# A change to a kernel

A Trainium2 kernel in Tile. Each change is traced through the code before it is run; then its result is given, and at the end why.

## The inputs

From the reference program:

~~~python
D_MODEL = 1024
BATCH = 1
SEQ = 512
DEPTH = 1
DEC_BATCH = 8
DEC_SEQ = 1
PAST_LEN = 2048
PAGE_SIZE = 128
HEAD_DIM = 64
ROPE_DIM = HEAD_DIM // 4
ROPE_THETA = 500000.0
DSWA_GROUPS = ((128, 1), (512, 4), (2048, 16))
HEADS_PER_GROUP = 4
N_GROUPS = len(DSWA_GROUPS)
A_HEADS = N_GROUPS * HEADS_PER_GROUP
A_QKV = A_HEADS * HEAD_DIM
A_OUT = HEADS_PER_GROUP * HEAD_DIM
BAND = 128
M_HEADS = 4
M_INNER = D_MODEL
M_DK = M_INNER // M_HEADS
M_DV = M_INNER // M_HEADS
CONV_W = 4
M_CHUNK = 64
D_FF = -(-(8 * D_MODEL) // (3 * 256)) * 256
PLE_DIM = 256
EPS = 1e-6
NEG = -1e30
OFF_AQ = 0
OFF_AK = OFF_AQ + A_QKV
OFF_AV = OFF_AK + A_QKV
OFF_MQ = OFF_AV + A_QKV
OFF_MK = OFF_MQ + M_INNER
OFF_MV = OFF_MK + M_INNER
OFF_MO = OFF_MV + M_INNER
OFF_MI = OFF_MO + M_INNER
OFF_MF = OFF_MI + M_HEADS
OFF_GA = OFF_MF + M_HEADS
OFF_GB = OFF_GA + D_MODEL
IN_COLS = OFF_GB + D_MODEL
kernel_name = 'dilated_swa_mlstm_hybrid_step'
~~~

The reference program's inputs, by name, type and shape:

~~~text
x_prompt: float32 [1, 512, 1024]
x_sample: float32 [8, 1, 1024]
cache_kv_w128: float32 [1, 8, 128, 2, 4, 64]
cache_kv_w512: float32 [1, 8, 512, 2, 4, 64]
cache_kv_w2048: float32 [1, 8, 2048, 2, 4, 64]
state_conv: float32 [1, 8, 3, 2048]
state_C: float32 [1, 8, 4, 256, 256]
state_n: float32 [1, 8, 4, 256]
state_m: float32 [1, 8, 4]
p_prompt: float32 [1, 1, 512, 256]
p_sample: float32 [1, 8, 1, 256]
norm_mix: float32 [1, 1024]
w_in: float32 [1, 1024, 8456]
conv_w: float32 [1, 4, 2048]
conv_b: float32 [1, 2048]
b_igate: float32 [1, 4]
b_fgate: float32 [1, 4]
mh_norm: float32 [1, 4, 256]
w_proj_a: float32 [1, 256, 1024]
w_proj_b: float32 [1, 1024, 1024]
w_out: float32 [1, 1024, 1024]
norm_ffn: float32 [1, 1024]
w_gate: float32 [1, 1024, 2816]
w_up: float32 [1, 1024, 2816]
w_down: float32 [1, 2816, 1024]
norm_ple: float32 [1, 1024]
w_ple_gate: float32 [1, 1024, 1024]
w_ple_proj: float32 [1, 256, 1024]
norm_final: float32 [1024]
~~~

## The kernel

This version passes the check below. Parts that the changes do not touch are left out, as marked.

~~~python
from contextlib import ExitStack
import numpy as np
import concourse.bass as bass
from concourse import mybir
F32 = mybir.dt.float32
F32R = mybir.dt.float32r
AF = mybir.ActivationFunctionType
ALU = mybir.AluOpType
AX = mybir.AxisListType
PSUM = bass.MemoryType.PSUM
DRAM = bass.MemoryType.DRAM
TP, TS = 512, 8
T = TP + TS
TH = T // 2
KD = 8
# ... lines 16 to 23 left out
def kernel_body(tc, a):
    nc = tc.nc
    with ExitStack() as ctx:
        const = ctx.enter_context(tc.tile_pool(name="const", bufs=1))
        sb = ctx.enter_context(tc.tile_pool(name="sb", bufs=1))
        psp = ctx.enter_context(tc.tile_pool(name="psp", bufs=1, space=PSUM))
        drp = ctx.enter_context(tc.tile_pool(name="drp", bufs=1, space=DRAM))
        ctx.enter_context(tc.manual_schedule())
        _body(nc, a, const, sb, psp, drp)
PAR = dict(SIDE=0.5, LIM=0.6, SLACK=0.3, THIN=1.2, BIAS=0.3, EVLIM=2.0)
class Clock:
    LAT = 0.12
    def __init__(self):
        self.t = dict(pe=0.0, act=0.0, dve=0.0, pool=0.0, sp=0.0, hw=0.0, dma=0.0)
        self.slot, self.count, self.wr, self.rd = {}, {}, {}, {}
        self.side, self.thin, self.table = 0.0, 0.0, None
    def key(self, ap):
        n = ap.tensor.name
        return self.slot.get(n, n)
    def new(self, tile, tag, bufs):
        i = self.count.get(tag, 0)
        self.count[tag] = i + 1
        self.slot[tile.tensor.name] = (tag, i % bufs)
        return tile
    def cost(self, eng, op, out, aps, args):
        n = max(x.free_size() for x in aps)
        if eng == "pe":
            n = out.free_size()
            if op == "transpose":
                return max(256, 2 * n) / 2400.0
            return (max(256, n) if aps[1].dtype == F32R else max(512, 4 * n)) / 2400.0 + 0.006
        psum = any(x.space == PSUM for x in aps)
        ones = sum(x.free_size() == 1 for x in aps)
        if eng == "act":
            c = (0.06 if psum else 0.1) + n * 0.000834 + 0.093 * ones
            fn = args[2] if op == "activation" else None
            if fn in (AF.Sqrt, AF.Silu, AF.Exp, AF.Tanh):
                s = AF.Exp if fn == AF.Tanh else fn
                if s != self.table:
                    c += 1.3
                self.table = s
            return c
        if eng == "dve":
            if op == "reciprocal":
                return 0.07 + n * 0.0064
            fast = op in ("tensor_copy", "tensor_scalar", "memset") and not psum
            return 0.06 + 0.06 * ones + n * (0.00052 if fast else 0.00104)
        per = dict(tensor_tensor=0.0021, tensor_scalar=0.0037,
                   tensor_copy=0.0035, memset=0.001)
        return 0.08 + n * per[op]
    def last(self, d, k, eng):
        return max((t for e, t in d.get(k, {}).items() if e != eng), default=0.0)
    def start(self, eng, outs, ins):
        s = self.t[eng]
        for x in ins:
            s = max(s, self.last(self.wr, self.key(x), eng))
        for x in outs:
            k = self.key(x)
            s = max(s, self.last(self.wr, k, eng), self.last(self.rd, k, eng))
        return s
    def mark(self, eng, outs, ins, end):
        for x in ins:
            self.rd.setdefault(self.key(x), {})[eng] = end
        for x in outs:
            self.wr.setdefault(self.key(x), {})[eng] = end
    def emit(self, eng, op, args, kw):
        aps = [x for x in list(args) + list(kw.values()) if hasattr(x, "tensor")]
        outs = [aps[0]]
        if "accum_out" in kw:
            outs.append(kw["accum_out"])
# ... lines 94 to 99 stand in the diff
            self.t["dma"] = max(self.t["dma"], self.t["hw"]) + args[0].nbytes() / 360e3
            self.mark("dma", outs, aps[1:], self.t["dma"] + 1.7)
            return
        end = s + self.cost(eng, op, aps[0], aps, args)
        self.t[eng] = end
        self.mark(eng, outs, aps[1:], end + self.LAT)
    def ready(self, x):
        return self.last(self.wr, self.key(x), None)
    def idle(self, tag, i, bufs):
        k = (tag, i % bufs)
        return max(self.last(self.wr, k, None), self.last(self.rd, k, None))
class Engine:
    def __init__(self, ck, name, e):
        self.ck, self.name, self.e = ck, name, e
    def __getattr__(self, op):
        fn = getattr(self.e, op)
        def call(*args, **kw):
            fn(*args, **kw)
            self.ck.emit(self.name, op, args, kw)
        return call
def _body(nc, a, const, sb, psp, drp):
    ck = Clock()
    V, S_, G_, PE, SP = (Engine(ck, n, e) for n, e in (
        ("dve", nc.vector), ("act", nc.scalar), ("pool", nc.gpsimd), ("pe", nc.tensor), ("sp", nc.sync)))
    NB = dict(raw=3, hi=3, lo=3, S=5, X=16, G=21, WK=4, OB=8, z=3, sw=1, zc=2, yc=2, y=4,
              P1=2, P2=2, cm=2, on=4, W0=2, W1=2, W2=2, W3=2, hm=2, sm=4, sm48=4,
              pp=2, b1=4)
    WIDTH = dict(W1=384, W2=256, W3=128, raw=512, hi=512, lo=512, zc=ZC, yc=ZC - 3)
    used = dict.fromkeys(("pp", "G", "WK", "b1", "z", "y", "zc", "yc", "S", "P1", "P2", "cm", "hm"), 0)
    def tl(tag, name, shape=None, dt=F32):
        w = WIDTH.get(tag, 520)
        if tag in used:
            used[tag] += 1
        return ck.new(sb.tile(list(shape or (128, w)), dt, name=name, tag=tag, bufs=NB[tag]), tag, NB[tag])
    def small(n, name):
        return tl("sm" if n <= 4 else "sm48", name, (128, n))
    def pair():
        used["pp"] += 1
        return ck.new(psp.tile([128, 2, 512], F32, name="pp", tag="pp", bufs=2), "pp", 2)
    def bank(shape=(128, 512)):
        used["b1"] += 1
        return ck.new(psp.tile(list(shape), F32, name="b1", tag="b1", bufs=4), "b1", 4)
    def f(x):
        return x.bitcast(F32)
    def p2(x):
        return x.rearrange("p (a b) -> p a b", a=2)
    def free(n, tag):
        used[tag] -= n
    SIDE, LIM, SLACK, THIN, BIAS, EVLIM = (PAR[k] for k in ("SIDE", "LIM", "SLACK", "THIN", "BIAS", "EVLIM"))
    def on(engs, *tiles, lim=None, **rooms):
        engs = engs.split()
        def ok():
            for tag, n in rooms.items():
                if used[tag] + n > NB[tag]:
                    return False
            now = ck.t["pe"]
            for tag, n in rooms.items():
                i = ck.count.get(tag, 0)
                if any(ck.idle(tag, i + j, NB[tag]) > now + SLACK for j in range(n)):
                    return False
            if engs[0] == "pe":
                if ck.side > SIDE:
                    return False
                t = now
            else:
                t = min(ck.t[e] for e in engs)
                if t > now + (LIM if lim is None else lim):
                    return False
                t = max(t, now) + 0.1
            return all(ck.ready(x) <= t for x in tiles)
        return ok
    def due(c):
        return c
    class Procs:
        def __init__(self):
            self.evs, self.live = [], []
        def spawn(self, gen, first=False):
            (self.evs if first else self.live).append([None, gen])
        def run(self):
            for q in (self.evs, self.live):
                for p in list(q):
                    while p[0] is None or p[0]():
                        try:
                            p[0] = next(p[1])
# ... lines 184 to 186 left out
    pr = Procs()
    idle = [0]
    def stall():
        t = ck.t["pe"]
        ck.side = 0.0
        feed()
        pr.run()
        if ck.t["pe"] == t:
            ck.t["pe"] += 0.1
            idle[0] += 1
            if idle[0] > 2000:
                dump()
        else:
            idle[0] = 0
    def dump():
        print(used, ck.t)
        for p in pr.evs + pr.live:
            g = p[1]
            t = []
            while g is not None and hasattr(g, "gi_frame") and g.gi_frame is not None:
                t.append((g.gi_code.co_name, g.gi_frame.f_lineno))
                g = g.gi_yieldfrom if g.gi_yieldfrom is not None else g.gi_frame.f_locals.get(".0")
            print(p[0], t)
        raise SystemExit
    def store(dst, src, then=None):
        def g():
            yield on("sp", src)
            SP.dma_start(dst, src)
            if then:
                then()
        pr.spawn(g())
    def pick(names, op, out, ins):
        def end(n):
            table, ck.table = ck.table, ck.table
            return ck.start(n, [out], ins) + ck.cost(n, op, out, [out] + ins, ()) + (BIAS if n == "dve" else 0.0)
        return min(names, key=end)
    ENG = dict(act=S_, dve=V, pool=G_)
    def copy(dst, src, names=("act", "dve")):
        n = pick(names, "tensor_copy", dst, [src])
        if n == "act":
            S_.copy(dst, src)
        else:
            ENG[n].tensor_copy(dst, src)
# ... lines 230 to 240 left out
    def square(dst, x):
        n = pick(("act", "pool"), "tensor_tensor", dst, [x])
        if n == "act":
            S_.activation(dst, x, AF.Square)
        else:
            G_.tensor_tensor(dst, x, x, op=ALU.mult)
    def split(hi, lo, src, scale=None):
        if scale is None:
            copy(hi, src)
            sub(lo, src, f(hi))
            return
        if pick(("act", "dve"), "tensor_scalar", hi, [src]) == "act":
            S_.activation(hi, src, AF.Copy, scale=scale)
        else:
            V.tensor_scalar(hi, src, scale, None, op0=ALU.mult)
        stt(lo, src, scale, f(hi), ALU.mult, ALU.subtract)
    def hl(src, tag, name, scale=None, w=520):
        hi = tl(tag, name + "h", (128, w), F32R)
        lo = tl(tag, name + "l", (128, w), F32R)
        split(hi, lo, src, scale)
        return hi, lo
    jobs, order = [], []
    order_pos = [0]
    copies = []
    for g, w in enumerate(WINS):
        for b in range(8):
            for r0 in range(0, w - 1, 256):
                copies.append((g, b, r0, min(w - 1, r0 + 256)))
    copies.reverse()
    def cache_copy():
# ... lines 271 to 278 stand in the diff
        return j
    def group(js):
        n = max(len(j["chunks"]) for j in js)
        for c in range(n):
            order.extend((j, c) for j in js if c < len(j["chunks"]))
    split_at, dma_at = [0], [0]
    raws, parts, kept = {}, {}, {}
    def dma_chunk():
        c = dma_at[0]
        j, ci = order[c]
        src, _, n = j["chunks"][ci]
        dma_at[0] += 1
        if j["keep"] and (j["keep"], ci) in kept:
            return
        if j["keep"]:
            kept[j["keep"], ci] = None
        raw = tl("raw", "raw", (128, 4, 128))
        SP.dma_start(raw[:, :n, :j["M"]], src)
        raws[c] = raw
    def split_chunk():
        c = split_at[0]
        j, ci = order[c]
        n, M, key = j["chunks"][ci][2], j["M"], j["keep"]
        split_at[0] += 1
        if c not in raws:
            parts[c] = kept[key, ci]
            return
        raw = raws.pop(c)[:, :n, :M]
        hi = tl(next(keeptags) if key else "hi", "whi", (128, 4, 128), F32R)
        lo = tl(next(keeptags) if key else "lo", "wlo", (128, 4, 128), F32R)
        split(hi[:, :n, :M], lo[:, :n, :M], raw)
        parts[c] = hi, lo
        if key:
            kept[key, ci] = hi, lo
    def feed(force=False):
        while split_at[0] < min(len(order), order_pos[0] + 3):
            while dma_at[0] < min(len(order), split_at[0] + 3):
                dma_chunk()
            if split_at[0] > order_pos[0] and split_at[0] in raws and not on("act dve", raws[split_at[0]])():
                break
            split_chunk()
        while dma_at[0] < min(len(order), split_at[0] + 3):
            dma_chunk()
    def have(r, k):
        return k in r if isinstance(r, dict) else k < len(r)
    def dense_to(end):
        for c in range(order_pos[0], end):
            order_pos[0] = c
            feed()
            j, ci = order[c]
            if j["i"] == 0:
                while used["pp"] >= 2:
# ... lines 331 to 333 left out
            src, k0, n = j["chunks"][ci]
            hi, lo = parts.pop(c)
            M, ps = j["M"], j["ps"]
            for kk in range(n):
# ... lines 338 to 340 left out
                pr.run()
                while not have(j["r"], k0 + kk):
                    stall()
                xh, xl = j["r"][k0 + kk]
                while max(ck.ready(x) for x in (hi, lo, xh, xl)) > ck.t["pe"]:
                    stall()
                s = ck.side
                for q, (w_, x_) in enumerate(((hi, xh), (hi, xl), (lo, xh))):
                    if q == 2:
                        feed()
                        pr.run()
                    for h in j["halves"]:
                        PE.matmul(ps[:M, h, :TH], w_[:, kk, :M], x_[:, h * TH:h * TH + TH],
# ... lines 354 to 361 stand in the diff
    def std(name, m):
        return [(a[name][m, hf], 4 * hf, 4) for hf in range(2)]
    xT = a["xT"]
    par = const.tile([128, 152], F32, name="par")
    gmix, gffn, gple, gfin = (par[:, 8 * i:8 * i + 8] for i in range(4))
    cw = par[:, 32:112].rearrange("p (m j) -> p m j", j=5)
# ... lines 368 to 373 left out
    eps_t = const.tile([128, 1], F32, name="eps_t")
# ... lines 375 to 378 left out
    flag = {}
    HS = [slice(h * TH, h * TH + TH) for h in range(2)]
    def norm(sq, name):
        yield on("pe", sq, b1=2)
        bk = [bank() for _ in range(2)]
        for h in range(2):
            PE.matmul(bk[h][:, :TH], ones, sq[:, HS[h]], start=True, stop=True)
        for h in range(2):
            S_.activation(rb[:, HS[h]], bk[h][:, :TH], AF.Sqrt, scale=1.0 / 1024, bias=eps_t)
# ... lines 388 to 390 left out
        flag[name] = True
# ... lines 392 to 396 left out
    def rows4(name, n=520):
        return tl("G", name, (4, n))
    drow = drp.tile([3, 4, 512], F32, name="drow")
    d24 = drp.tile([4, 24], F32, name="d24")
    s24b = const.tile([128, 4, 24], F32, name="s24b")
    ucol = const.tile([128, 4, 4], F32, name="ucol")
    def ev_gates(ps):
        yield on("act dve", ps, G=1)
# ... lines 405 to 410 stand in the diff
        V.tensor_scalar(gt, gt, gbias, None, op0=ALU.add)
        ig = gt[0:4]
        lf, fz, ab, ez, nz = (rows4(n) for n in ("lf", "fz", "ab", "ez", "nz"))
        bcs, uu, cm, mt, wkr = (rows4(n) for n in ("bcs", "uu", "cm", "mt", "wkr"))
        bcs, uu, cm, wkr = (t[:, :TP] for t in (bcs, uu, cm, wkr))
        V.tensor_copy(fz, gt[32:36])
# ... lines 417 to 419 left out
        S_.activation(ez, ab, AF.Exp, scale=-1.0)
# ... lines 421 to 444 left out
        V.tensor_tensor_scan(cm, uu, uu, 0.0, op0=ALU.max, op1=ALU.max)
        yield on("dve")
        V.tensor_tensor(mt[:, :TP], bcs, cm, op=ALU.add)
        ncl = const.tile([4, 1], F32, name="ncl")
        V.tensor_scalar(ncl, cm[:, 511:512], -1.0, None, op0=ALU.mult)
# ... lines 450 to 456 left out
        S_.activation(wkr, uu, AF.Exp, bias=ncl)
        S_.activation(s24[:, 0:8], lfm, AF.Exp)
        S_.activation(s24[:, 8:16], s24[:, 8:16], AF.Exp)
        S_.activation(s24[:, 16:24], mt[:, TP:], AF.Exp, scale=-1.0)
# ... lines 461 to 468 left out
        SP.dma_start(drow[0], cm)
# ... lines 470 to 474 left out
        free(11, "G")
# ... lines 476 to 478 left out
        flag["rows"] = True
    def ev_rope(kind, g, i):
        def gen(ps):
            yield on("dve", rope, ps, lim=EVLIM, z=1)
            z = tl("z", "z")
            sw = tl("sw", "sw")
            V.stream_shuffle(p2(sw), ps, SW)
            V.tensor_tensor(p2(z), ps, p2(rC), op=ALU.mult)
            free(1, "pp")
            yield on("dve pool", sw)
            mul(sw, sw, rS)
            yield on("dve pool", sw, z)
            add(z, z, sw)
            yield on("act dve", z, G=2)
            hi, lo = (tl("G", "qk"[kind] + x, (128, TP), F32R) for x in "hl")
            if g == 0:
                split(hi, lo, z[:, :TP])
            else:
                split(*(t.rearrange("p (r j) -> p r j", r=4) for t in (hi, lo)),
# ... lines 498 to 505 left out
    def ev_va(g, i):
        def gen(ps):
            yield on("act dve", ps, lim=EVLIM, z=1)
# ... lines 509 to 514 left out
            yield on("pe", z, cst, b1=1, G=1)
            v = tl("G", "v", (128, 4, 128))
# ... lines 517 to 532 left out
    def load_wkb(h):
        yield lambda: "rows" in flag
# ... lines 535 to 537 left out
    def ev_conv(h, w, dt):
        m = 8 * w + 2 * h + dt
        def gen(ps):
            if w == 0 and dt == 1:
                pr.spawn(load_wkb(h))
            yield on("act dve", ps, lim=EVLIM, zc=1, yc=1)
            zc = tl("zc", "zc")
            y = tl("yc", "yc")
            zs = zc[:, ZO:ZC].rearrange("p (b j) -> p b j", j=4)
            copy(p2(zc[:, 3:523]), ps)
            free(1, "pp")
            G_.memset(zc[:, 0:3], 0.0)
            G_.tensor_copy(zs[:, :, 0:3], cst_s[:, m])
            G_.tensor_copy(zs[:, :, 3], zc[:, TP + 3:TP + 11])
            yield on("act", zc)
            S_.activation(y, zc[:, 0:ZC - 3], AF.Identity, scale=cw[:, m, 0:1], bias=cw[:, m, 4:5])
            for j in range(1, 4):
                yield on("dve", y)
                stt(y, zc[:, j:j + ZC - 3], cw[:, m, j:j + 1], y, ALU.mult, ALU.add)
            yield on("act", y)
            G_.tensor_copy(convo[:, m, 0:3], zc[:, TP:TP + 3])
            G_.tensor_copy(convo[:, m, 3:27].rearrange("p (b j) -> p b j", j=3), zs[:, :, 1:4])
            S_.activation(zc[:, 0:ZC - 3], y, AF.Tanh, scale=0.5)
            yield on("dve", zc)
            stt(y, zc[:, 0:ZC - 3], 1.0, y, ALU.add, ALU.mult)
            free(1, "zc")
            sc = (0.5, 1.0 / 32)[w]
            yield on("act dve", y, G=2)
            ml["qk"[w], h, dt] = hl(y[:, :TP], "G", "m" + "qk"[w], scale=sc, w=512)
            G_.tensor_scalar(qkm[:, h, w, dt], y[:, ZO:ZC - 3:4], sc, None, op0=ALU.mult)
            if w == 0:
                free(1, "yc")
            else:
# ... lines 571 to 576 left out
                yield on("pe", kw, b1=1, WK=2)
                hi = tl("WK", "kwh", (128, 4, 128), F32R)
                lo = tl("WK", "kwl", (128, 4, 128), F32R)
# ... lines 580 to 582 left out
                free(1, "yc")
                yield on("act dve", bk)
                split(hi, lo, bk)
# ... lines 586 to 588 left out
    def ev_vm(h, vt):
        def gen(ps):
            yield on("act dve", ps, lim=EVLIM, z=1)
# ... lines 592 to 595 left out
            if vt == 0:
                yield on("pe", z, b1=1, G=4)
                ml["vt", h] = [tuple(tl("G", n, (128, 2, 256), F32R) for n in ("vmh", "vml")) for _ in range(2)]
# ... lines 599 to 606 left out
            for q, (hi, lo) in enumerate(ml["vt", h]):
                c = slice(128 * vt, 128 * vt + 128)
                split(hi[:, :, c], lo[:, :, c], bk[:, 2 * q:2 * q + 2])
# ... lines 610 to 612 left out
    def ev_tanh(tag, key, scaled=True):
        room = {tag: 1} if tag in used else {}
        def gen(ps):
            if tag in ("P1", "P2"):
                yield lambda: ("loads", 3) in flag
            if scaled:
                yield on("act", ps, lim=EVLIM, **room)
                t = tl(tag, "th", (128, 520))
                S_.activation(p2(t), ps, AF.Tanh, scale=0.5)
                free(1, "pp")
            else:
                yield lambda: "r0" in flag
                yield on("dve", rb, lim=EVLIM, **room)
                t = tl(tag, "th", (128, 520))
                V.tensor_tensor(p2(t), ps, p2(rb), op=ALU.mult)
                free(1, "pp")
                yield on("act", t)
                S_.activation(t, t, AF.Tanh, scale=0.5)
            ml[key] = t
        return gen
    oas = const.tile([128, 2, 8], F32, name="oas")
    oaf = {}
    def attn_unit(i, lay, blk, P, o_sb, st):
        qs_ = slice(blk * 128, blk * 128 + 128)
        if lay == 0:
            k0 = max(0, blk - 1)
            n = (blk - k0 + 1) * 128
            parts = [(0, slice(k0 * 128, k0 * 128 + n), 0, n)]
            mask = cst[:, C_M0 + 256 - n:C_M0 + 256]
            vals = [(0, k) for k in range(k0, blk + 1)]
        else:
            n = 256
            parts = [(g, qs_, 128 * (g - 1), 128) for g in (1, 2)]
# ... lines 646 to 694 left out
        return sb.tile([128, n], F32, name=name, tag=name, bufs=1)
# ... lines 696 to 758 left out
        of = tl("on", "oaf", (128, 512))
# ... lines 760 to 765 left out
    def attn_sample():
# ... lines 767 to 834 left out
        V.tensor_reduce(mx[0:32], scf, axis=AX.X, op=ALU.max)
        V.tensor_scalar(mx[0:32], mx[0:32], -0.125, None, op0=ALU.mult)
        yield on("act", mx)
        S_.activation(scf, scf, AF.Exp, scale=0.125, bias=mx[0:32], accum_out=den[0:32])
# ... lines 839 to 863 left out
        V.tensor_reduce(oas, twv.rearrange("p i g b -> p i b g"), axis=AX.X, op=ALU.add)
        for bp in range(4):
            yield on("pe", *vb, b1=1)
            pv = bank((128, 2, 2, 2))
            for b in range(2):
                for i in range(2):
                    c = (2 * bp + b) * 4 + 2 * i
                    yield on("pe", pT)
                    yield lambda: ck.t["pe"] > ck.thin + THIN
                    ck.thin = ck.t["pe"]
# ... lines 874 to 876 left out
            free(3, "S")
            if bp < 3:
                yield on("sp", S=3)
# ... lines 880 to 886 left out
        flag["oas"] = True
    junk = const.tile([128, 256], mybir.dt.bfloat16, name="junk")
    def mlstm_sample(h):
        yield lambda: all(("k", h, dt) in ml for dt in range(2)) and "rows" in flag
        yield on("pe", qkm, b1=1, S=1)
        bk = bank((8, 2, 2, 128))
        rows = tl("S", "mrows", (8, 2, 256))
# ... lines 894 to 902 left out
        free(1, "S")
# ... lines 904 to 908 left out
        def load_qk(b):
            qb, kb = tl("P1", "qb", (128, 2, 256)), tl("P2", "kb", (128, 2, 256))
# ... lines 911 to 913 left out
        def load_c(b):
            ct = tl("S", "ct", (128, 2, 256))
# ... lines 916 to 918 left out
        def loads():
            for b in range(8):
                if b % 2 == 0:
                    yield on("sp", dr, P1=1, P2=1)
                    qks[b] = load_qk(b)
                yield on("sp", S=1)
                cts[b] = load_c(b)
            flag["loads", h] = True
        pr.spawn(loads())
        for b in range(8):
# ... lines 929 to 932 left out
            if pick(("act", "dve"), "tensor_scalar", cur, [cur]) == "act":
                S_.activation(cur, cur, AF.Copy, scale=s24b[:, h, b:b + 1])
# ... lines 935 to 943 left out
            if b % 2:
                free(1, "P1")
                free(1, "P2")
            store(a["C_s"][h, b], cur, lambda: free(1, "S"))
# ... lines 948 to 963 left out
        S_.activation(dn[:, 0:8], bk[:, 0:8], AF.Abs)
# ... lines 965 to 969 left out
    def mlstm_prompt(h):
        yield lambda: "rows" in flag and all((n, h, t) in ml for n in ("q", "k", "v", "kw") for t in range(2))
        yield on("sp", cm=2)
        cmb, emb = tl("cm", "cmb", (128, 512)), tl("cm", "emb", (128, 512))
        SP.dma_start(cmb, drow[0, h].partition_broadcast(128))
        SP.dma_start(emb, drow[1, h].partition_broadcast(128))
        for dt in range(2):
# ... lines 977 to 984 left out
            free(2, "WK")
# ... lines 986 to 990 left out
        flag[f"state{h}"] = True
        yield on("act", emb)
        S_.activation(emb, emb, AF.Exp, scale=-1.0)
        W = []
        def e_part(s):
            n = TP - 128 * s
            w = tl("hm", "Wf", (128, 512))
# ... lines 998 to 1001 left out
        yield on("dve", cmb, hm=1)
        w = e_part(0)
        for s in range(4):
            n = TP - 128 * s
            yield on("act", w)
            S_.activation(w[:, :n], w[:, :n], AF.Exp, scale=-1.0, bias=ucol[:, s, h:h + 1])
# ... lines 1008 to 1016 left out
            if s < 3:
                yield on("dve", hm=1)
# ... lines 1019 to 1022 left out
            hi = tl(f"W{s}", f"W{s}h", None, F32R)[:, :n]
            lo = tl(f"W{s}", f"W{s}l", None, F32R)[:, :n]
            yield on("act dve", w)
            split(hi, lo, w[:, :n])
            free(1, "hm")
            W.append((hi, lo, n))
# ... lines 1029 to 1034 stand in the diff
            c = slice(128 * vt, 128 * vt + 128)
            yield on("pe", W[0][1], b1=2 - vt)
            nu = bank()
            if vt == 0:
                dn = bank()
            for s, (hi, lo, n) in enumerate(W):
# ... lines 1041 to 1049 left out
            yield on("act dve", nu, hm=1, y=1)
            hm = tl("hm", "hm")
            sq = tl("y", "sqh", (128, 512))
            copy(hm[:, :TP], nu)
            S_.activation(sq, nu, AF.Square)
            free(1, "b1")
            nums.append(hm)
            if vt == 0:
                sqh = sq
                yield on("act", dn)
                free(1, "cm")
                da = tl("cm", "da")
                S_.activation(da[:, :TP], dn, AF.Abs)
# ... lines 1063 to 1069 left out
        free(4, "G")
        yield on("act", da)
        S_.activation(da[:, :TP], da[:, :TP], AF.Square, scale=EPS ** 0.5)
# ... lines 1073 to 1084 left out
        S_.activation(da[:, TP:], dns[:, 0:8], AF.Square, scale=EPS ** 0.5)
# ... lines 1086 to 1088 left out
        S_.activation(da, da, AF.Sqrt)
# ... lines 1090 to 1092 left out
        for vt in range(2):
            og = ml["og", h, vt]
            yield on("dve pool", da, nums[vt])
            mul(nums[vt], nums[vt], da)
            yield on("dve", nums[vt], og)
            stt(og, og, 1.0, nums[vt], ALU.add, ALU.mult)
        free(2, "hm")
        free(2, "cm")
        ml["ob", h] = True
# ... lines 1102 to 1108 stand in the diff
    def j_attn(i, part):
        kind, g = divmod(part, 3)
        if kind < 2:
            j_w(6 * kind + 2 * g + i, ev_rope(kind, g, i))
        else:
            j_w(12 + 2 * g + i, ev_va(g, i))
    def j_mo(h, vt):
# ... lines 1116 to 1122 stand in the diff
                j_w(18 + 8 * w + 2 * h + dt, ev_conv(h, w, dt))
        for vt in range(2):
            j_w(34 + 2 * h + vt, ev_vm(h, vt))
# ... lines 1126 to 1132 stand in the diff
    j_mo(2, 0)
    j_head(1)
    j_mo(2, 1)
    j_head(2)
    j_mo(3, 0)
    j_mo(3, 1)
    j_head(3)
    RING = ("zc", "yc", "P1", "P2")
    for m in range(4):
        for w in range(2):
            j_w(50 + 8 * w + m, ev_tanh(RING[m % 4], ("g", w, m)))
    n_win = len(order)
    SP.dma_start(par, a["par"])
    xr = [tl("G", f"xr{k}") for k in range(KD)]
    for k in range(KD):
        SP.dma_start(xr[k], xT[:, k])
        if k in (0, 2, 5):
            dma_chunk()
    SP.dma_start(rope, a["rope"])
    SP.dma_start(cst, a["cst"])
    SP.dma_start(cst_s, a["sconv"])
    SP.dma_start(nst, a["sn"])
    V.memset(eps_t, EPS)
# ... lines 1156 to 1177 stand in the diff
            sq = tl("y", "sq")
            square(sq, xr[k])
            if k == 0:
                acc = sq
                continue
            yield on("dve pool", sq)
# ... lines 1184 to 1191 stand in the diff
    pr.spawn(chain(*[mlstm_prompt(h) for h in range(4)]))
    def ms():
        yield from mlstm_sample(0)
        yield lambda: all((k, g, 1) in attn for k in range(3) for g in range(3))
        yield from attn_sample()
        for h in range(1, 4):
            yield from mlstm_sample(h)
    pr.spawn(ms())
    dense_to(n_win)
    oa = []
    def mk_oa():
        yield lambda: 1 in oaf and "oas" in flag and "state3" in flag
        for i in range(2):
            yield on("act dve", oaf[i], WK=2)
            hi = tl("WK", "oah", None, F32R)
            lo = tl("WK", "oal", None, F32R)
            split(hi[:, :TP], lo[:, :TP], oaf[i])
            split(hi[:, TP:], lo[:, TP:], oas[:, i])
            oa.append((hi, lo))
# ... lines 1211 to 1213 left out
    def mk_ob():
        for h in range(4):
            yield lambda h=h: ("ob", h) in ml
            for vt in range(2):
                yield on("act dve", ml["og", h, vt], G=2)
                k = 2 * h + vt
                ob[k] = hl(ml["og", h, vt], "G", "ob", scale=mhh[:, k:k + 1])
    pr.spawn(mk_oa())
    pr.spawn(mk_ob())
    mixtags = iter(["G"] * 5 + ["W0"] * 2 + ["hm"] * 2 + ["cm"] * 2 + ["S"] * 2 + ["sw"] + ["X"] * 2)
    mix = []
    def ev_pa(m):
        def gen(ps):
            yield lambda: ("g", 0, m) in ml
            yield on("dve", ml["g", 0, m], lim=EVLIM, y=1)
# ... lines 1229 to 1233 left out
    def ev_pb(m):
        def gen(ps):
            yield lambda: ("g", 1, m) in ml
            yield on("dve", ml["g", 1, m], lim=EVLIM, z=1)
# ... lines 1238 to 1247 left out
            hi = tl(next(mixtags), "mixh", (128, 520), F32R)
            lo = tl(next(mixtags), "mixl", (128, 520), F32R)
            split(hi, lo, ta, 0.5)
            free(1, "y")
            mix.append((hi, lo))
        return gen
    OA, OBR = (lambda: oa), (lambda: ob)
    for m in range(8):
        job([(a["w_pa"][m], 0, 2)], OA, ev_pa(m))
        job(std("w_pb", m), OBR, ev_pb(m))
        if m + 4 < 8:
            for w in range(2):
                j_w(50 + 8 * w + m + 4, ev_tanh(RING[m % 4], ("g", w, m + 4)))
    hres, xs2, xs3 = [], [], []
    ssq = {}
    def add_sq(x, name, w=520):
# ... lines 1264 to 1267 left out
        n, acc = ssq.get(name, (0, sq))
# ... lines 1269 to 1272 left out
    def next_norm(name):
        yield lambda: ssq.get(name, (0, 0))[0] == 8
        yield from norm(ssq[name][1], name)
    xres = {}
    def ev_out(m):
        def gen(ps):
            ht = xres.pop(m)
            yield on("dve", ht, lim=EVLIM)
            V.tensor_tensor(p2(ht), ps, p2(ht), op=ALU.add)
            free(1, "pp")
            hres.append(ht)
            load_xres(m + 3)
            yield on("act dve", ht)
            xs2.append(hl(ht, "X", "x2", scale=gffn[:, m:m + 1]))
            yield from add_sq(ht, "r2")
        return gen
    def load_xres(m):
        if m < 8:
            xres[m] = tl("OB", "h1")
            SP.dma_start(xres[m], xT[:, m])
    def ev_down(m):
        def gen(ps):
            yield on("dve", ps, lim=EVLIM)
# ... lines 1296 to 1302 stand in the diff
    g2 = [job(std("w_out", m), MIX, ev_out(m), group=1) for m in range(2)]
    group(g2)
# ... lines 1305 to 1317 stand in the diff
                V.tensor_tensor(p2(sg), ps, p2(rb), op=ALU.mult)
                free(1, "pp")
                yield on("act", sg)
                S_.activation(sg, sg, AF.Silu)
            else:
                yield on("act", ps, lim=EVLIM, y=1)
                sg = tl("y", "sg")
                S_.activation(p2(sg), ps, AF.Silu)
                free(1, "pp")
            sgs[j] = sg
# ... lines 1328 to 1334 stand in the diff
            us = tl("z", "us")
# ... lines 1336 to 1342 stand in the diff
            hi = tl(next(hidtags), "hidh", (128, 520), F32R)
            lo = tl(next(hidtags), "hidl", (128, 520), F32R)
            split(hi, lo, us)
# ... lines 1346 to 1357 stand in the diff
            for q in js:
                group([q])
    for m in range(8):
        job([(a["w_down"][m, :, 4 * c:4 * c + min(4, NFF - 4 * c)], 4 * c, min(4, NFF - 4 * c)) for c in range(6)],
            HID, ev_down(m))
    n_down = len(order)
    pe = []
    ppt = {}
    def load_pe():
        for k in range(2):
            yield on("sp", z=1)
            t = tl("z", "pt")
            SP.dma_start(t, a["pT"][:, k])
            yield on("act dve", t)
            pe.append(hl(t, "on", "pe"))
            free(1, "z")
# ... lines 1374 to 1380 stand in the diff
        return gen
    sq_last = {}
    def ev_pg(m, h):
        def gen(ps):
            ps = ps[:, h]
            yield lambda: "r3" in flag
            yield on("dve", rb, lim=EVLIM, z=1)
# ... lines 1388 to 1391 left out
            S_.activation(gs, gs, AF.Tanh, scale=0.5)
            if m == 7:
                S_.activation(warm, eps_t, AF.Sqrt)
            yield on("dve", gs, ppt[m])
            stt(gs, gs, 1.0, ppt[m][:, HS[h]], ALU.add, ALU.mult)
            hm = hres[m][:, HS[h]]
            yield on("dve", gs)
            stt(hm, gs, 0.5, hm, ALU.mult, ALU.add)
            free(1, "z")
            if m < 7:
                yield from add_sq(hm, ("r4", h), TH)
            else:
                yield on("act pool", hm, y=1)
                sq_last[h] = tl("y", "sql")[:, :TH]
                square(sq_last[h], hm)
        return gen
    def last_norm(h):
        yield lambda: ssq.get(("r4", h), (0, 0))[0] == 7
# ... lines 1410 to 1419 left out
        S_.activation(rl, bk[:, :TH], AF.Sqrt, scale=1.0 / 1024, bias=eps_t)
        yield on("dve", rl)
        V.reciprocal(rl, rl)
        free(1, "b1")
        for m in range(8):
            yield on("dve", rl, hres[m])
            hm = hres[m][:, HS[h]]
# ... lines 1427 to 1433 stand in the diff
    for h in range(2):
        for m in range(8):
            job(std("w_pg", m), X3, ev_pg(m, h), half=h, keep=("pg", m))
            if h == 0 and m + 2 < 8:
                job([(a["w_pp"][m + 2], 0, 2)], PEI, ev_pp(m + 2))
    dense_to(n_out - 18)
    for m in range(3):
        load_xres(m)
    dense_to(n_out)
    SP.dma_start(a["conv"], convo)
# ... lines 1444 to 1450 stand in the diff
    dense_to(n_down)
    pr.spawn(next_norm("r3"))
    rb2 = tl("y", "rb2")
    for h in range(2):
        pr.spawn(last_norm(h))
    dense_to(len(order))
    while pr.evs or pr.live:
        stall()
    while copies:
        cache_copy()
def _rope():
    c = np.zeros((128, 1040), np.float32)
    half = 8
    inv = np.power(500000.0, -np.arange(half, dtype=np.float64) / half).astype(np.float32)
# ... lines 1465 to 1492 left out
def _tiles(w, nk=4):
    K, N = w.shape
    t = w.reshape(K // (128 * nk), nk, 128, N // 128, 128)
    return np.ascontiguousarray(t.transpose(3, 0, 2, 1, 4))
def _layout(i):
# ... lines 1498 to 1514 left out
    w = i["w_in"][0]
    d["w_in"] = _tiles(np.concatenate([w[:, :6400], w[:, 6408:]], 1))
# ... lines 1517 to 1523 left out
    d["w_gate"] = _tiles(i["w_gate"][0])
    d["w_up"] = _tiles(i["w_up"][0])
# ... lines 1526 to 1541 left out
def _results(o):
# ... lines 1543 to 1547 left out
    for g, w in enumerate(WINS):
        keep = min(w, 512)
        out.append(kv[512 - keep:512, :, g][None, None])
        new = kv[512:, :, g].reshape(8, 1, 2, 4, 64)
        out.append(np.concatenate([o[f"kvout{g}"].reshape(8, w - 1, 2, 4, 64), new], 1)[None])
    cv = o["conv"]
    out.append(cv[:, :, 0:3].transpose(2, 1, 0).reshape(3, 2048)[None, None])
    out.append(cv[:, :, 3:].reshape(128, 16, 8, 3).transpose(2, 3, 1, 0).reshape(8, 3, 2048)[None])
    out.append(o["C_p"].reshape(4, 256, 256)[None, None])
    out.append(o["C_s"].transpose(1, 0, 4, 3, 2).reshape(8, 4, 256, 256)[None])
    n = o["n"].transpose(3, 1, 2, 0).reshape(9, 4, 256)
    out.append(n[0][None, None])
    out.append(n[1:][None])
    out.append(o["m_p"].reshape(1, 1, 4))
    out.append(o["m_s"].T[None])
    return tuple(np.ascontiguousarray(t) for t in out)
def _build(nc, d, tile_context):
    aps = {}
    for n, v in d.items():
        aps[n] = nc.dram_tensor(f"in_{n}", v.shape, mybir.dt.from_np(v.dtype), kind="ExternalInput").ap()
    for n, s in _OUT.items():
        aps[n] = nc.dram_tensor(f"out_{n}", s, F32, kind="ExternalOutput").ap()
    with tile_context(nc) as tc:
        kernel_body(tc, aps)
def kernel(**inputs):
    import concourse.bacc as _bacc
    import concourse.tile as _tile
    from concourse.bass_utils import run_bass_kernel_spmd as _run
# ... lines 1576 to 1580 left out
~~~

## The check

Each version is built for the chip and then run in the instruction-level simulator with its race detector on. The run must end, and the outputs must be finite and agree with the reference within bounds. A version can fail by a data race, a semaphore race, a deadlock, NaN or inf, wrong values, a read of memory that it has not written, or a refusal by the build. The simulator fills memory that was never written with NaN and refuses most reads of bytes that still belong to an earlier tile. Tile gives a tile its slot at its first write; tiles of one tag take their slots in the order in which the code first writes them, while other ready work may be reordered; a deadlock over slots is found when the kernel is built.

## Change 1, to the kernel above

~~~diff
--- before.py
+++ after.py
@@ -94,6 +94,9 @@
         if op == "tensor_tensor_reduce":
             outs.append(args[-1])
         s = self.start(eng, outs, aps[1:])
+        for x in aps:
+            if self.key(x)[0] in ("P1",):
+                print("EM", eng, op, x.tensor.name, self.key(x), round(s, 1))
         if op == "dma_start":
             self.t["sp"] = s + 0.06
             self.t["hw"] = max(self.t["hw"], s) + 0.45
@@ -271,8 +274,8 @@
         if copies:
             g, b, r0, r1 = copies.pop()
             SP.dma_start(a[f"kvout{g}"][b, r0:r1], a[f"cache{g}"][b, r0 + 1:r1 + 1])
-    def job(chunks, rhs, evac, M=128, group=None, half=None, keep=None, mark=None):
-        j = dict(chunks=chunks, rhs=rhs, evac=evac, M=M, keep=keep, mark=mark, halves=(0, 1) if half is None else (half,), nk=sum(c[2] for c in chunks), i=0)
+    def job(chunks, rhs, evac, M=128, group=None, half=None, keep=None):
+        j = dict(chunks=chunks, rhs=rhs, evac=evac, M=M, keep=keep, halves=(0, 1) if half is None else (half,), nk=sum(c[2] for c in chunks), i=0)
         jobs.append(j)
         if group is None:
             order.extend((j, c) for c in range(len(chunks)))
@@ -354,8 +357,6 @@
                                   start=(j["i"] == 0 and q == 0), stop=(j["i"] == j["nk"] - 1 and q == 2))
                     ck.side = 0.0
                 j["i"] += 1
-                if j["mark"] is not None:
-                    j["mark"].append(j["i"])
             if j["i"] == j["nk"]:
                 pr.spawn(j["evac"](ps[:M, :, :TH]), first=True)
         order_pos[0] = end
@@ -405,6 +406,8 @@
         gt = tl("G", "gt", (36, 520))
         copy(p2(gt), ps)
         free(1, "pp")
+        pr.spawn(gate_rows(gt))
+    def gate_rows(gt):
         yield lambda: "r0" in flag
         yield on("dve", rb, G=10)
         V.tensor_tensor(gt, gt, rb[:36], op=ALU.mult)
@@ -1029,6 +1032,9 @@
             if s < 3:
                 w = wn
         free(8, "G")
+        for t in X0T:
+            if t in used:
+                free(1, t)
         nums = []
         sqh = None
         for vt in range(2):
@@ -1102,7 +1108,7 @@
     def chain(*gens):
         for g in gens:
             yield from g
-    xs0, xs, mark0 = [], [], []
+    xs0, xs = [], []
     X0, X = (lambda: xs0), (lambda: xs)
     def j_w(m, evac):
         job(std("w_in", m), X, evac)
@@ -1116,7 +1122,9 @@
         j_w(42 + 2 * h + vt, ev_tanh("OB", ("og", h, vt)))
     group([job([(a["wg"][:, 0:4], 0, 4), (a["wg"][:, 4:8], 4, 4)], X0, ev_gates, M=36, group=1),
            job(std("w_in", 42), X0, ev_tanh("OB", ("og", 0, 0), False), group=1)])
-    job(std("w_in", 43), X0, ev_tanh("OB", ("og", 0, 1), False), mark=mark0)
+    for m in (1, 2):
+        job(std("w_in", 42 + m), X0, ev_tanh("OB", ("og", m // 2, m % 2), False))
+    n_pre = len(order)
     def j_head(h):
         for w in range(2):
             for dt in range(2):
@@ -1126,7 +1134,6 @@
     for p in range(9):
         j_attn(0, p)
     j_head(0)
-    j_mo(1, 0)
     for p in range(9):
         j_attn(1, p)
     j_mo(1, 1)
@@ -1156,22 +1163,22 @@
     V.memset(ones, 1.0)
     warm = const.tile([128, 1], F32, name="warm")
     S_.activation(warm, eps_t, AF.Tanh)
+    X0T = ["WK"] * 4 + ["S"] * 5 + ["P1"] * 2 + ["P2"] * 2 + ["cm"] * 2 + ["hm"]
+    x0tags = iter(X0T)
     def prep():
         for k in range(KD):
             yield on("act dve", xr[k], par)
-            xs0.append(hl(xr[k], "X", "x", scale=gmix[:, k:k + 1]))
-    def renorm(src, gain, parts, mark, out, last=None):
+            parts = [tl(next(x0tags), "x0", (128, 520), F32R) for _ in range(2)]
+            split(*parts, xr[k], gmix[:, k:k + 1])
+            xs0.append(parts)
+    def renorm(src, gain, tag, out):
         for k in range(KD):
-            yield lambda: len(mark) > k
             yield on("dve", rb, src[k], y=1)
             t = tl("y", "xn")
             V.scalar_tensor_tensor(t, src[k], gain[:, k:k + 1], rb, op0=ALU.mult, op1=ALU.mult)
             yield on("act dve", t)
-            split(*parts[k], t)
+            out.append(hl(t, tag, "xn"))
             free(1, "y")
-            out.append(parts[k])
-        if last:
-            last()
     def first_norm():
         for k in range(KD):
             yield on("act pool", xr[k], y=1)
@@ -1184,8 +1191,11 @@
             add(acc, acc, sq)
             free(1, "y")
         yield from norm(acc, "r0")
-        yield from renorm(xr, gmix, xs0, mark0, xs)
+        yield from renorm(xr, gmix, "X", xs)
         free(8, "G")
+        yield lambda: order_pos[0] >= n_pre
+        for t in X0T:
+            free(1, t)
     pr.spawn(prep())
     pr.spawn(first_norm())
     pr.spawn(chain(attn_prompt(0), attn_prompt(1)))
@@ -1296,7 +1306,7 @@
             V.tensor_tensor(p2(hres[m]), ps, p2(hres[m]), op=ALU.add)
             free(1, "pp")
             yield on("act dve", hres[m])
-            xs3.append(hl(hres[m], "X", "x3", scale=gple[:, m:m + 1]))
+            xs3.append(hl(hres[m], "G", "x3", scale=gple[:, m:m + 1]))
             yield from add_sq(hres[m], "r3")
         return gen
     MIX = lambda: mix
@@ -1305,13 +1315,14 @@
     for m in range(2, 8):
         job(std("w_out", m), MIX, ev_out(m))
     n_out = len(order)
-    hidtags = iter(["G"] * 21 + ["WK"] * 4 + ["S"] * 5 + ["sw"] * 1 + ["P1"] * 2 + ["P2"] * 2 + ["cm"] * 2
-                   + ["hm"] * 2 + ["W0"] * 2 + ["zc"] * 2 + ["yc"] * 2)
+    hidtags = iter(["G"] * 5 + ["WK"] * 4 + ["S"] * 5 + ["sw"] * 1 + ["P1"] * 2 + ["P2"] * 2 + ["cm"] * 2
+                   + ["hm"] * 2 + ["W0"] * 2 + ["zc"] * 2 + ["yc"] * 2 + ["X"] * 16)
     hid = []
     sgs = {}
+    NPRE = 2
     def ev_gate(j):
         def gen(ps):
-            if j == 0:
+            if j < NPRE:
                 yield lambda: "r2" in flag
                 yield on("dve", rb, lim=EVLIM, y=1)
                 sg = tl("y", "sg")
@@ -1328,7 +1339,7 @@
         return gen
     def ev_up(j):
         def gen(ps):
-            if j == 0:
+            if j < NPRE:
                 yield lambda: "r2" in flag
             yield lambda: j in sgs
             yield on("dve", sgs[j], ps, lim=EVLIM, z=1)
@@ -1336,7 +1347,7 @@
             V.tensor_tensor(p2(us), ps, p2(sgs.pop(j)), op=ALU.mult)
             free(1, "pp")
             free(1, "y")
-            if j == 0:
+            if j < NPRE:
                 yield on("dve pool", us, rb)
                 mul(us, us, rb)
             yield on("act dve", us)
@@ -1346,12 +1357,12 @@
             free(1, "z")
             hid.append((hi, lo))
         return gen
-    xn2, mark2 = [], []
+    xn2 = []
     XN = lambda: xn2
     X2, X3, HID = (lambda: xs2), (lambda: xs3), (lambda: hid)
     for j in range(NFF):
-        x_, mk = (X2, mark2) if j == 0 else (XN, None)
-        js = [job(std("w_gate", j), x_, ev_gate(j), group=1), job(std("w_up", j), x_, ev_up(j), group=1, mark=mk)]
+        x_ = X2 if j < NPRE else XN
+        js = [job(std("w_gate", j), x_, ev_gate(j), group=1), job(std("w_up", j), x_, ev_up(j), group=1)]
         if j == 0:
             group(js)
         else:
@@ -1374,7 +1385,7 @@
     def ev_pp(m):
         def gen(ps):
             yield on("act dve", ps)
-            t = tl("G", "ppt")
+            t = tl("X", "ppt")
             copy(p2(t), ps)
             free(1, "pp")
             ppt[m] = t
@@ -1427,7 +1438,7 @@
             stt(hm, hm, gfin[:, m:m + 1], rl, ALU.mult, ALU.mult)
             store(a["y"][m][:, HS[h]], hres[m][:, HS[h]])
     PEI = lambda: pe
-    keeptags = iter(["G"] * 13 + ["WK"] * 4 + ["S"] * 5 + ["P1"] * 2 + ["P2"] * 2 + ["cm"] * 2 + ["hm"] * 2
+    keeptags = iter(["X"] * 8 + ["G"] * 5 + ["WK"] * 4 + ["S"] * 5 + ["P1"] * 2 + ["P2"] * 2 + ["cm"] * 2 + ["hm"] * 2
                     + ["W0"] * 2)
     for m in range(2):
         job([(a["w_pp"][m], 0, 2)], PEI, ev_pp(m))
@@ -1444,7 +1455,7 @@
     SP.dma_start(a["n"], nout)
     def norm2():
         yield from next_norm("r2")
-        yield from renorm(hres, gffn, xs2, mark2, xn2)
+        yield from renorm(hres, gffn, "G", xn2)
     pr.spawn(norm2())
     dense_to(n_down - 12)
     pr.spawn(load_pe())
~~~

### Trace

1. The diff, hunk by hunk.
- `Clock.emit`: a host-side `print` for keys of tag "P1".
- `job`, `dense_to`: the `mark` argument and list are removed.
- `ev_gates`: split after `free(1, "pp")`; the rest becomes the spawned `gate_rows(gt)`.
- `mlstm_prompt`: after `free(8, "G")`, a new loop frees one count for each entry of `X0T`.
- `mark0` is removed. The pre-norm jobs on `X0` become columns 43 and 44; `n_pre` is recorded; `j_mo(1, 0)` is removed.
- `X0T`: 16 tags (WK 4, S 5, P1 2, P2 2, cm 2, hm 1). `prep` takes its [128, 520] F32R pairs from them instead of "X".
- `renorm`: the mark wait goes; it writes fresh tiles through `hl(t, tag, "xn")`.
- `first_norm`: renorm into "X", then waits for `n_pre` and frees `X0T`.
- `ev_down`: `xs3` moves from "X" to "G".
- `hidtags`: G 21 becomes G 5 plus X 16. `NPRE = 2` in `ev_gate`, `ev_up` and the job loop.
- `ev_pp`: `ppt` moves from "G" to "X". `keeptags`: G 13 becomes X 8 plus G 5.
- `norm2`: renorm into "G".

2. The print. `self.key(x)` returns a tuple or a name string, and `[0]` is valid on both. No instruction is emitted.

3. Column 44. For m = 1 the key is `("og", 0, 1)` at column 43; for m = 2 it is `("og", 1, 0)` at column 44. The removed `j_mo(1, 0)` used `42 + 2*1 + 0 = 44`, the same tile. The unscaled path multiplies by `rb` after "r0", which matches the unnormalised `xs0`. The column is computed exactly once.

4. `gate_rows`. Both parts still contain a yield, so both are generators. `gt` is written by `copy(p2(gt), ps)` before the spawn.

5. Space for `prep`. A tag is sized to its largest tile. WK, S and P1 already hold 520-wide tiles in the passing code ("oah", `hidh`, `hidl` through `hidtags`), as do P2, cm and hm. No slot grows.

6. Do the x0 tiles fit their rings? They take WK 4 of 4, S 5 of 5, P1 2 of 2, P2 2 of 2, cm 2 of 2 and hm 1 of 2. Their last readers are the `X0` matmuls, all before `n_pre`. `tl` raises `used`, and `first_norm` lowers it after `order_pos[0] >= n_pre`. Later users wait for room: `on("sp", cm=2)`, `P1=1, P2=1`, `S=1`, `WK=2`. The first 16 frees balance the 16 allocations.

7. The new loop in `mlstm_prompt`. `X0T` is bound in `_body` before the generator runs, so the name resolves. `used` holds WK, S, P1, P2, cm and hm, so `if t in used` is true for all 16 entries. Each head therefore subtracts WK 4, S 5, P1 2, P2 2, cm 2 and hm 1 with no matching allocation. After head 0 the offsets are S −5, P1 −2, P2 −2, cm −2, WK −4, hm −1. After head 3 they are S −20, P1 −8, P2 −8, cm −8, WK −16, hm −4. From head 0 on, the test `used[tag] + n > NB[tag]` no longer holds back an allocation into a full ring.

8. Does the second guard cover it? It is `ck.idle(tag, i + j, NB[tag]) > now + SLACK`. It sees only accesses already emitted. A live tile whose last reader has not yet been emitted counts as idle once its load is complete. The ring can then advance onto it.

9. Follow `loads()` for a head after the offset. `on("sp", dr, P1=1, P2=1)` and `on("sp", S=1)` pass on the count alone. P1 has 2 slots: b = 0 takes slot 0, b = 2 slot 1, and b = 4 needs slot 0 again. In the passing code b = 4 waited for `free(1, "P1")` at b = 1. Now it waits only for the modelled completion of the first load, about 0.45 + 0.7 + 1.7 µs. S has 5 slots: `ct` for b = 0..4 fills them, and b = 5 needs the slot of b = 0. In the passing code that waited for the `then` of `store(a["C_s"][h, b], cur, ...)`, called after `SP.dma_start(dst, src)`.

10. Where does that lead? `store` and `load_c` share `SP`, and the program runs under `tc.manual_schedule()` in emitted order. Most of the lines that compute `cur` for each b are left out (929 to 932 and 935 to 943), so the pace of the consumers cannot be counted. The loads need only the sync queue, while the store of b = 0 needs its compute chain and `ready(src)`. If the load of b = 5 is emitted before the store of b = 0, it needs a slot that only a later instruction on the same queue releases. The P1 load for b = 4 blocks the queue in the same way when it is ahead of a load that work emitted before the readers of b = 1 on their engine depends on. Tile waits for the release rather than overwriting, so the result is a slot cycle, not stale data. Sample heads 1 to 3 run after `attn_sample`, and at least the later ones run after prompt head 0 has passed the loop.

11. The same offset reaches `ev_tanh` on RING: `on("act", ps, P1=1)` and the `ev_conv` wait `WK=2` before "kwh". For WK, the tiles of head h+1 can be allocated while those of head h await the matmuls ahead of `free(2, "WK")`. Those matmuls need only their own inputs, so this cycle is possible but not shown.

12. The X ring. Order of allocation: `xs` 16, mix X 2, `xs2` 16, hid 16, then `ppt` 8 and kept weights 8. The first two mix tiles in X are the last mix pair, written after the final `j_w` gate jobs that read `xs[0]`; this is unchanged in position. `xs2` entries 15 and 16 take the slots of mix[7], read by `w_out` job 7 before `ev_out(7)`. Hid X tiles are the last 16 of 44 (j = 14..21), long after `xs2` is dead at j = 2. The `ppt` and kept tiles total 16 of 16 and follow the hid tiles. The first `ev_pp` jobs come after the down jobs in `order`.

13. The G ring. Mix takes 5, `xn2` 16, hid 5, `xs3` 16, keep 5, in a ring of 21. The hid G tiles (j = 0..2) land on the mix slots, dead after `w_out`. `xs3` lands on the `xn2` slots, dead after the last up job. The kept G 5 land on hid slots, dead after down. `renorm` waits for no G room, but `mk_ob` tiles are dead by then. The counts are 28 + 16 = 44 = 2·22 hid tiles, and `keeptags` gives 32 = 8·2·2.

14. `NPRE = 2`. For j = 1 the gate evacuation holds its PSUM pair until "r2". That flag depends on `ev_out` and two `b1` banks, not on `pp`, so `stall()` lets `norm2` set it. Both gate and up for j < 2 are scaled by `rb`, consistent with `xs2`.

15. Weighing. Values, shapes and space close in steps 3 to 5 and 12 to 14. The open fault is the repeated free in `mlstm_prompt`, which is certain and removes the room guards for S, P1, P2, cm and WK. Its likely consequence is a load on the sync queue needing a slot that a later store or reader frees, found as a slot deadlock at build. The exact interleaving depends on the clock model and omitted lines, so a lucky order remains possible. The forecast is a deadlock.

Verdict before the run: it deadlocks (chance of passing: 17 in 100).

### Result

The version deadlocked.

~~~text
DeadlockException: Deadlock detected!
Tile qb_4586 (needed by I-4588, InstDMACopy from kernel.py::120) is waiting for a slot of tag 'P1' of pool 'sb' (bufs=2); all of that tag's slots are held by qb_4488, qb_4496.
If the tiles on a line above must be live at the same time, raise bufs= for their tag or give some of them another tag.
  line 1589, in kernel: _build(nc, d, _tile.TileContext)
  line 1581, in _build: with tile_context(nc) as tc:
~~~

## Trying a fix

Step 7's repeated release is the fault, in the form step 9 gives for P1: with `bufs=2` held by `qb_4488` and `qb_4496`, the load `I-4588` of `qb_4586` was let through. `first_norm` already returns all 16 counts, so the loop in `mlstm_prompt` has to go.

~~~diff
--- before.py
+++ after.py
@@ -1033,7 +1033,4 @@
                 w = wn
         free(8, "G")
-        for t in X0T:
-            if t in used:
-                free(1, t)
         nums = []
         sqh = None
~~~

Without the loop, every `X0T` allocation has one release, in `first_norm`, after `n_pre`. A third `qb` must then wait for `free(1, "P1")`, and S, P2, cm, hm and WK regain their guards too. The counts for the moved X and G tiles close on the printed lines. The remaining risk is a `stall()` without progress or a slot cycle in the new G and X order that this deadlock hid; a pass is more likely. Chance of passing: 82 in 100.

The patched version passed the check.

The patched version passed, though it was not run on a chip. The three lines went alone, so the run ties the deadlock to them. It does not show that the S or WK cycles would have closed. The patch cures the fault and gives up no part of the change that the moved tiles need. "The counts for the moved X and G tiles close" is loose: `hidtags` holds 45 tags for 44 tiles.

## Why change 1 failed

A tile gets its slot at its first write, and in a full ring only once a holder is released. The check's description gives the first half of that rule, and the message shows the second. Before the change, one `tl` raised the count and one `free` lowered it, so the guard in `on` kept the load in `loads()` from being emitted until that release stood ahead of it. Which left-out reader closes the cycle is not printed.

On a chip. The build stops while the instructions are being ordered, so no program exists and nothing reaches a chip.

The trace in hindsight. Steps 7 and 9 decided it, and the per-head offsets of step 7 recount correctly.

Steps 12 and 13 miscount `hidtags`. It lists 29 tags before the X entries, so 29 + 16 = 45 tags serve 44 hid tiles, not 28 + 16 = 44. The hid tiles in X are the last 15, from the `lo` tile of j = 14, not the last 16. The miscount does not bear on the wait, and the patched version passed with the spare tag.

Step 10 rested on left-out consumer lines and put the S ring first. The message reports the wait among the `qb` tiles, and no lucky order arose.

Step 13 assumed that all 16 `xn2` tiles are allocated before the first hid tile in G. Both follow "r2" and no printed line orders them, so its slot mapping is not shown.

Step 14 is wrong that the gate evacuation of j = 1 holds its PSUM pair until "r2". The gate and up jobs of j = 0 hold both `pp` slots until then, so `while used["pp"] >= 2:` keeps the j = 1 gate from taking a pair before "r2". This does not bear on the wait.

To carry over. When a change adds a `free` to host-side counters that gate emission into a tag's ring, pair each count that it frees with one `tl` and count how often the enclosing generator runs. An unmatched `free` can let a write into a full ring be emitted ahead of the work that releases the slot.
